# A change to a kernel

A Trainium2 kernel in raw Bass for eight cores. Each change is traced through the code before it is run; then its result is given, and at the end why.

## The inputs

From the reference program:

~~~python
D_MODEL = 2048
BATCH = 8
SEQ = 2048
DEPTH = 2
N_A_LAYERS = DEPTH // 2
N_B_LAYERS = DEPTH - N_A_LAYERS
NH_A = 8
DK_A = D_MODEL // 2 // NH_A
DV_A = D_MODEL // NH_A
QK_A = NH_A * DK_A
V_A = NH_A * DV_A
CONV_A = 4
CHUNK = 64
A_IN_COLS = 2 * QK_A + 3 * V_A + 2 * NH_A
NH_B = 16
DH_B = 128
W_B = NH_B * DH_B
QBLOCK = 128
ALPHA = (2.0 * DEPTH) ** 0.25
BETA = (8.0 * DEPTH) ** -0.25
LN_EPS = 1e-5
kernel_name = "yoco_mlstm_stickbreaking_hybrid"
def setup_inputs(seed: int = 0) -> dict:
    key = jax.random.key(seed)
    ks = jax.random.split(key, 16)
    f32 = jnp.float32
    nrm = lambda k, shape: jax.random.normal(k, shape, f32)
    x = nrm(ks[0], (BATCH, SEQ, D_MODEL))
    a_w_in = nrm(ks[1], (N_A_LAYERS, D_MODEL, A_IN_COLS)) * D_MODEL ** -0.5
    i_bias = 0.1 * nrm(ks[2], (N_A_LAYERS, NH_A))
    f_bias = jnp.linspace(3.0, 6.0, NH_A, dtype=f32)[None, :] + 0.1 * nrm(ks[3], (N_A_LAYERS, NH_A))
    a_gate_b = jnp.concatenate([i_bias, f_bias], axis=-1)
    a_conv_w = nrm(ks[4], (N_A_LAYERS, CONV_A, 2 * QK_A)) * CONV_A ** -0.5
    a_conv_b = 0.01 * nrm(ks[5], (N_A_LAYERS, 2 * QK_A))
    a_head_g = 1.0 + 0.02 * nrm(ks[6], (N_A_LAYERS, V_A))
    a_w_out = nrm(ks[7], (N_A_LAYERS, V_A, D_MODEL)) * (V_A ** -0.5) * BETA
    a_ln_g = 1.0 + 0.02 * nrm(ks[8], (N_A_LAYERS, D_MODEL))
    a_ln_b = 0.02 * nrm(ks[9], (N_A_LAYERS, D_MODEL))
    kv_w = nrm(ks[10], (D_MODEL, 2 * W_B)) * D_MODEL ** -0.5
    b_w_in = nrm(ks[11], (N_B_LAYERS, D_MODEL, 2 * W_B)) * D_MODEL ** -0.5
    b_w_out = nrm(ks[12], (N_B_LAYERS, W_B, D_MODEL)) * (W_B ** -0.5) * BETA
    b_ln_g = 1.0 + 0.02 * nrm(ks[13], (N_B_LAYERS, D_MODEL))
    b_ln_b = 0.02 * nrm(ks[14], (N_B_LAYERS, D_MODEL))
    return {"x": x, "a_w_in": a_w_in, "a_gate_b": a_gate_b, "a_conv_w": a_conv_w, "a_conv_b": a_conv_b,
            "a_head_g": a_head_g, "a_w_out": a_w_out, "a_ln_g": a_ln_g, "a_ln_b": a_ln_b,
            "kv_w": kv_w, "b_w_in": b_w_in, "b_w_out": b_w_out, "b_ln_g": b_ln_g, "b_ln_b": b_ln_b}
~~~

## The kernel

This version passes the check below. Parts that the changes do not touch are left out, as marked.

~~~python
import contextlib
import math
import numpy as np
import concourse.bass as bass
import concourse.mybir as mybir
from concourse.bass_utils import run_bass_kernel_spmd
F32 = mybir.dt.float32
BF16 = mybir.dt.bfloat16
AF = mybir.ActivationFunctionType
ALU = mybir.AluOpType
AX = mybir.AxisListType
S = 2048
D = 2048
KC = 16
NT = 16
NH_A = 8
NH_B = 16
NI = NH_A * NT
ALPHA = (2.0 * 2) ** 0.25
LN_EPS = 1e-5
SCALE = 128.0 ** -0.5
LAST = NH_B - 1
NR = 44
WV_COLS = [slice(0, 256 * KC)] + [slice(256 * KC + 2048 * q, 256 * KC + 2048 * q + 2048) for q in range(4)]
X0 = [(None, None, q) for q in range(4)]
FIRST = [(0, 0, None), X0[0]] + [(u, 0, None) for u in (1, 2, 3)] + [X0[1]] + [(u, 4, None) for u in range(4)]
FIRST += [X0[2], (0, 8, None), (1, 8, None), X0[3], (2, 8, None), (3, 8, None)]
ENGINES = ("pe", "act", "dve", "pool", "sp")
def qk_unit(b):
    if b < 16:
        return b % 4 // 2, b // 4, b % 2
    return b // 8, b % 8 // 2, b % 2
def qk_bank(b):
    return (3, 4, 6, 7)[b % 4] if b < 16 else 3 + b % 2
PROLOGUE = [(8, 2), (8, 3)]
def u_slot(b):
    h, tb, kind = qk_unit(b)
    base = 4 if h == 1 else 0
    return base + kind + 2 * (tb % 2), base + kind + 2 * ((tb + 1) % 2)
def u_before(b):
    return -1 if b < 8 else b - 8 if b < 16 else b - 8 if b < 18 else -1 if b < 20 else b - 4
def acc_slot(b):
    return b % 4 if b < 16 else b % 2
def acc_before(b):
    return b - 4 if b < 16 else b - 2
def qk_number(h, tb, kind):
    return 4 * tb + 2 * h + kind if h < 2 else 8 * h + 2 * tb + kind
OA = [(t, nb) for nb in range(4) for t in range(3)]
OA += [(t, nb) for t in range(3, NT - 2) for nb in range(4)]
OA += [(t, nb) for nb in range(4) for t in (NT - 2, NT - 1)]
OA_AT = {x: n for n, x in enumerate(OA)}
def ax_slot(t):
    return 0 if t == 0 else t + 3 if t < 4 else (t - 3) % 4
def ax_before(t):
    return max([x for x in range(t) if ax_slot(x) == ax_slot(t)] + [-1])
def ax_loads(t):
    return sum(ax_slot(x) == ax_slot(t) for x in range(t + 1))
def pj_unit(n):
    h, r = n // 16, n % 16
    if h == LAST:
        return h, (0, 1, 3, 2)[r % 4], r // 4
    return (h, r % 4, r // 4) if h == 0 else (h, r // 4, r % 4)
def pj_number(h, kind, tb):
    if h == LAST:
        return 16 * h + 4 * tb + (0, 1, 3, 2)[kind]
    return 16 * h + (4 * tb + kind if h == 0 else 4 * kind + tb)
PJ_Z = [n for n in range(16 * NH_B) if pj_unit(n)[1] == 3]
PJ_Z_AT = {n: m for m, n in enumerate(PJ_Z)}
BLOCKS = [(h, gq, j) for h in range(NH_B) for gq in range(4) for j in range(4)]
def block_size(k):
    return 4 * BLOCKS[k][1] + BLOCKS[k][2] + 1
def block_chunks(k):
    return [(max(0, b - 4), b) for b in range(block_size(k), 0, -4)]
CHUNKS = [(k, ci) for k in range(len(BLOCKS)) for ci in range(len(block_chunks(k)))]
CHUNK_AT = {x: c for c, x in enumerate(CHUNKS)}
PIECES = [(k, ci) for k in range(len(BLOCKS)) for ci in range(0, len(block_chunks(k)), 2)]
PIECE_AT = {x: p for p, x in enumerate(PIECES)}
def chunks_to(k):
    return CHUNK_AT[k, len(block_chunks(k)) - 1] + 1
def pieces_to(k):
    return PIECE_AT[k, (len(block_chunks(k)) - 1) // 2 * 2] + 1
def ring(sizes, limit):
    at, over, pos = [], [], 0
    for i, n in enumerate(sizes):
        if pos + n > limit(i):
            pos = 0
        at.append(pos)
        over.append(max([q for q in range(i) if at[q] < pos + n and pos < at[q] + sizes[q]] + [-1]))
        pos += n
    return at, over
AA_POS, AA_OVER = ring([block_size(k) for k in range(len(BLOCKS))], lambda i: 32)
G_POS, G_OVER = ring([4 * (g % 4) + 4 for g in range(4 * NH_B)], lambda g: NR if g < 56 else 28)
MG_DIRECT = (4 * NH_B - 8, 4 * NH_B - 4)
MG_FREE = max(g for g in range(4 * NH_B) if G_POS[g] + 4 * (g % 4) + 4 > 28)
OB = [(t, nb) for nb in range(4) for t in range(3)] + [(t, nb) for t in range(3, NT) for nb in range(4)]
OB_AT = {x: n for n, x in enumerate(OB)}
def timetable():
    row = {e: [] for e in ENGINES}
    def put(e, t, step, i=0):
        row[e].append((t, step, i))
    qk_end = {}
    t = 9.0
    for tb in range(4):
        if tb == 0:
            for t, u, c, c1 in ((12, 0, 0, 4), (13, 1, 0, 4), (14, 2, 0, 4), (15, 3, 0, 4), (18, 0, 4, 8), (19, 1, 4, 8),
                                (20, 2, 4, 8), (21, 3, 4, 8), (24.9, 0, 8, 12), (26.4, 1, 8, 12), (29, 0, 12, 16),
                                (30, 1, 12, 16), (31, 2, 8, 16), (33, 3, 8, 16)):
                put("pe", t, "qks", (tb, u, c, c1))
                t += 0.217 * (c1 - c)
                qk_end[u] = t
                if u == 3 and c < 8 or u == 1 and c == 12:
                    put("pe", t, "gate", (0, c - c % 8 if c == 12 else c, c1))
            continue
        w = 4 if tb == 1 else 8
        for c in range(0, KC, w):
            if tb == 3 and c == 8:
                put("pe", t, "gate", (3, 0, 16))
                t += 1.9
                t_gate = t
            for u in range(4):
                if tb == 3 and (c, u) in PROLOGUE:
                    put("pe", t, "pro", PROLOGUE.index((c, u)))
                    t += 0.4
                put("pe", t, "qks", (tb, u, c, c + w))
                t += w * 0.2165
                qk_end[4 * tb + u] = t
        if tb < 3:
            put("pe", t, "gate", (tb, 0, 16))
            t += 1.9
    put("dve", t_gate + 0.2, "pd", 0)
    put("act", t_gate + 0.6, "pa", 0)
    put("dve", t_gate + 4.1, "pd", 1)
    put("dve", t_gate + 6.2, "pd", 2)
    put("dve", t_gate + 8.6, "pd", 3)
    put("dve", t_gate + 9.0, "pd", 4)
    put("dve", t_gate + 12.4, "pd", 5)
    put("act", t_gate + 12.9, "pa", 1)
    pst, prec, pv, poz = {}, {}, {}, {}
    put("pe", t, "pro", 2)
    t += 0.4
    put("pe", t, "v", (0, 0, 16))
    t += 16 * 0.11
    pv[0] = max(t, t_gate + 13.2)
    put("pe", t, "oz", (0, 0, 8))
    t += 8 * 0.217
    put("pe", t, "pro", 3)
    t += 0.4
    put("pe", t, "oz", (1, 0, 7))
    t += 7 * 0.217
    put("pe", t, "v", (1, 0, 16))
    t = max(t, pv[0] + 0.8) + 16 * 0.11
    pv[1] = t
    put("pe", t, "oz", (0, 8, 16))
    t += 8 * 0.217
    poz[0] = t
    for i in range(1, NI):
        if i == 1:
            for x in (0, 1):
                put("pe", t, "st", x)
                t += 0.06
                pst[x] = t
            put("pe", t, "oz", (i, 7, 11))
            t += 4 * 0.217
            put("pe", t, "rec", 0)
            t += 0.33
            prec[0] = t
            put("pe", t, "oz", (i, 11, 15))
            t += 4 * 0.217
            put("pe", t, "rec", 1)
            t += 0.33
            prec[1] = t
            put("pe", t, "oz", (i, 15, 16))
            t += 0.217
            poz[1] = t
            continue
        put("pe", t, "v", (i, 0, 9))
        t += 9 * 0.11
        put("pe", t, "st", i)
        pst[i] = t + 0.1
        t += 0.06
        put("pe", t, "v", (i, 9, 16))
        t += 7 * 0.11
        pv[i] = t
        put("pe", t, "oz", (i, 0, 7))
        t += 7 * 0.217
        put("pe", t, "rec", i)
        t += 0.33
        prec[i] = t
        put("pe", t, "oz", (i, 7, 16))
        t += 9 * 0.217
        poz[i] = t
        h = i // 16 + 1
        if 2 <= h < NH_A and i % 2:
            b = 8 * h + i % 16 // 2
            put("pe", t, "qk", b)
            t += 16 * 0.217
            qk_end[b] = t
    tap, qt = {-1: 0}, {-4: 0, -3: 0, -2: 0, -1: 0}
    for b in range(8 * NH_A):
        h, tb, kind = qk_unit(b)
        e = qk_end[b]
        if tb:
            put("act", e + 0.1, "pad", b)
        elif h > 1:
            put("pool", e - 1.5, "pad", b)
        put("act", e + 0.15, "u", b)
        a = max(e + 0.7, qt[acc_before(b)] + 1.3)
        put("act", a, "acc", b)
        s = max(a + 0.85, tap[b - 1] + 2.35)
        for k in range(3):
            put("dve", s + 0.78 * k, "tap", (b, k))
        tap[b] = s
        put("act", s + 2.5, "sig", b)
        qt[b] = s + 3.2
        put("pool", qt[b], "qt", b)
        if kind:
            put("sp", qt[b] + 1.4, "kn", b)
    hb = {}
    for i in range(NI):
        put("act", pv[i] + 0.1, "vx", i)
        put("act", poz[i] + 0.1, "sg", i)
        put("dve", poz[i] + 0.8, "t1", i)
        put("pool", poz[i] + 1.3, "gg", i)
        put("dve", pst[i] + 0.1, "stm", i)
        put("dve", prec[i] + 0.2, "c32", i)
        if i % 16 < 15:
            put("act", prec[i] + 0.8, "cb", i + 1)
        s = max(poz[i] + 1.0, prec[i] + 0.3)
        put("dve", s, "rca", i)
        put("pool", s + 1.6, "pow", i)
        put("dve", max(poz[i] + 2.1, s + 1.65), "hn", i)
        hb[i] = max(poz[i] + 2.1, s + 1.65) + 0.6
        put("dve", hb[i], "hb", i)
        put("sp", hb[i] + 0.6, "ma", i)
    put("pool", 0.0, "first")
    put("pool", 0.1, "const")
    for h in range(2, NH_A):
        w = qk_end[15] + 0.2 if h == 2 else poz[16 * (h - 2)] + 4.0
        put("pool", w, "wq", 2 * h)
        put("pool", w + 0.01, "wq", 2 * h + 1)
    put("pool", qt[15] + 1.5, "wv", 1)
    for h in range(2, NH_A):
        put("pool", poz[16 * (h - 1) - 1] + 1.5, "wv", h)
    for k in range(80):
        put("pool", poz[math.ceil(6 + 1.25 * k)] + 3.0, "cast", k)
    for tb in range(4):
        put("pool", poz[16 * 7 + 4 * tb + 3] + 2.0, "awo", tb)
    t += 0.5
    done = {}
    po = {}
    behind = []
    for n, (tile, nb) in enumerate(OA):
        if n < 12 and n % 3 == 0:
            t = max(t, hb[112 + 2] + 6.0)
        put("pe", t, "oa", n)
        t += 16 * 0.2165
        po[n] = t
# ... lines 258 to 270 left out
    for tile in range(NT):
# ... lines 272 to 274 left out
        if prev < 0:
            s = qt[63] + 1.0 if tile == 0 else poz[111] + 1.0 if tile < 4 else hb[127] + 0.7
        else:
            s = done[prev] + 5.0
# ... lines 279 to 297 left out
    def z_ready():
        if c == len(CHUNKS):
            return math.inf
        k = CHUNKS[c][0]
        if AA_OVER[k] >= 0 and AA_OVER[k] not in tt_end:
            return math.inf
        h, gq, _ = BLOCKS[k]
        r = max(evd.get(pj_number(h, k, tb), math.inf) for k in (0, 1) for tb in range(gq + 1)) + 1.0
        if c == 0:
            r = max(r, done[15] + 3.0)
        return max(r, scan_end[c - 5] + 1.6 if c > 4 else 0)
    def transposes():
        nonlocal sp_free
        while held and (G_OVER[held[0] // 4] < 0 or G_OVER[held[0] // 4] in av_end):
            k = held.pop(0)
            s = max(sub_end[k] + 0.1, sp_free, av_end.get(G_OVER[k // 4], 0) + 0.1)
            put("sp", s, "tt", k)
            sp_free = s + 1.3
            tt_end[k] = s + 2.0 + 0.25 * block_size(k)
    def output_group():
        nonlocal t, ob
        put("pe", t, "ob", ob)
        t += 16 * 0.217
        s = max(t + 0.1, res_at.get(ob - 1, 0) + 1.4, xa_at() + 8.0 if ob < 12 else 0)
        put("dve", s, "resb", ob)
        late = min(1.0, max(0, clk["dve"] - s))
        clk["dve"] = max(clk["dve"], s) + 1.4
        res_at[ob], ob_end[ob] = s, s + 0.7 + late
        ob += 1
    def xa_at():
        return max(evd[pj_number(LAST, 3, 3)], av_end.get(59, 0)) + 0.5
    def av_ready():
        if g == 4 * NH_B or 4 * g + 3 not in tt_end:
            return math.inf
        h, gq = g // 4, g % 4
        r = max([tt_end[4 * g + 3]] + [vvd.get((h, tb), math.inf) for tb in range(gq + 1)])
        r = max(r, evd.get(pj_number(h, 3, gq), math.inf))
        return max(r + {59: 6.0, 60: 6.0, 62: 12.0, 63: 10.0}.get(g, 4.0), st_end.get(g - 1, 0) + 0.9)
# ... lines 336 to 412 left out
    behind = []
    for m, (tile, nb) in enumerate(OB):
        e = max(ob_end[m], res_at[m] - 0.1)
        if nb == 3:
# ... lines 417 to 450 left out
def build():
    nc = bass.Bass("TRN2", target_bir_lowering=False)
    dt_in = lambda name, shape: nc.dram_tensor(name, shape, F32, kind="ExternalInput").ap()
# ... lines 454 to 469 left out
    y_out = nc.dram_tensor("y", [S, D], F32, kind="ExternalOutput").ap()
    internal = lambda name, shape: nc.dram_tensor(name, shape, BF16, kind="Internal").ap()
# ... lines 472 to 476 left out
    with contextlib.ExitStack() as es:
        sb = lambda name, shape, dt: es.enter_context(nc.sbuf_tensor(name, shape, dt))
        sem = lambda name: es.enter_context(nc.semaphore(name))
        sems = lambda name, n: [sem(f"{name}{i}") for i in range(n)]
        REG = {"X": sb("REGX", [128, 32768], BF16), "H": sb("REGH", [128, 32768], BF16), "W": sb("REGW", [128, 39168], BF16)}
        def tile(reg, off, shape, dt):
            n = math.prod(shape) * (2 if dt is F32 else 1)
            o = int(off * 512)
            v = REG[reg][:, o:o + n]
            if dt is F32:
                v = v.bitcast(F32)
            if len(shape) == 2:
                v = v.rearrange("p (a b) -> p a b", a=shape[0])
            elif len(shape) == 3:
                v = v.rearrange("p (a b c) -> p a b c", a=shape[0], b=shape[1])
            return v
        ID32 = sb("ID32", [128, 128], F32)
        ONE32 = sb("ONE32", [128, 128], F32)
        MASKC = sb("MASKC", [128, 128], F32)
        MASKL = sb("MASKL", [128, 128], F32)
        PRT = sb("PRT", [128, 80], F32)
        SM = sb("SM", [128, 4], F32)
        BNS = sb("BNS", [128, 6, 4, 6], F32)
        BST = sb("BST", [128, 2, 6], F32)
        BMVB = sb("BMVB", [128, 4, 4], F32)
        PSA = es.enter_context(nc.psum_tensor("PSA", [128, 4096], F32))
        PS = [PSA[:, i * 512:(i + 1) * 512] for i in range(8)]
        V, G, A_, P_, SP = nc.vector, nc.gpsimd, nc.scalar, nc.tensor, nc.sync
        XT = [tile("X", 16 * i, [KC, 512], BF16) for i in range(4)]
        WQ = [tile("H", 4 * i, [KC, 128], BF16) for i in range(4)]
        WV = [tile("H", 16 + 24 * i, [KC * 768], BF16) for i in range(2)]
        WVV = [w[:, 0:256 * KC].rearrange("p (c n) -> p c n", c=KC) for w in WV]
        WVG = [w[:, 256 * KC:].rearrange("p (c n) -> p c n", c=KC) for w in WV]
# ... lines 510 to 512 left out
        KN = [tile("W", woff[i] + 8, [NT, 128], BF16) for i in range(2)]
        ACC = [tile("W", 12 + 2 * i, [512], F32) for i in range(2)]
        SIG = [tile("W", 16 + 2 * i, [512], F32) for i in range(2)]
        ACC += [tile("H", 48.5 + 2 * i, [512], F32) for i in range(2)]
        SIG += [tile("H", 52.5 + 2 * i, [512], F32) for i in range(2)]
        U = [tile("W", 20 + 2.0625 * i, [528], F32) for i in range(4)]
        U += [tile("H", 40 + 2.0625 * i, [528], F32) for i in range(4)]
        o = 40.5
        def wt(kb, shape, dt):
            nonlocal o
            o += kb
            return tile("W", o - kb, shape, dt)
        VX = [wt(0.515625, [264], BF16) for i in range(4)]
        SG = [wt(2, [512], F32) for i in range(2)]
        T1 = [wt(1, [256], F32) for i in range(2)]
        GG = [wt(1, [256], F32) for i in range(3)]
        HN = [wt(1, [256], F32) for i in range(2)]
        HB = [wt(0.5, [256], BF16) for i in range(8)]
        CB = [wt(0.515625, [264], BF16) for i in range(2)]
        C32 = wt(1.03125, [264], F32)
        STM = [wt(0.25, [128], BF16) for i in range(3)]
        HG = wt(8, [2048], F32)
        WW, FL, DB, GI, SPF, BP, AL, TMP, TRIU = [wt(0.5, [128], F32) for _ in range(9)]
        ROW = wt(2, [4, 128], F32)
        MROW = wt(0.5625, [144], F32)
        GB = wt(0.0625, [16], F32)
        WG = wt(0.5, [KC, 16], BF16)
        SST = wt(0.125, [2, 16], F32)
        assert o <= 76.5, o
        MGA = [tile("W", 4 * i, [KC, 128], BF16) for i in range(4)]
        AX_ = [tile("W", 16 + 8 * i, [2048], F32) for i in range(4)] + [tile("H", 16 + 8 * i, [2048], F32) for i in range(3)]
        LGA = [tile("W", 48, [2048], F32), tile("W", 60, [2048], F32)]
        XB = [tile("W", 68 + 4 * i, [2048], BF16) for i in range(2)]
        X1 = [tile("H", 16 * tb, [KC, 512], BF16) for tb in range(4)]
        WSA = tile("X", 0, [4, KC * 128], BF16)
        WS = [WSA[:, i, :].rearrange("p (c n) -> p c n", c=KC) for i in range(4)]
        TT = tile("X", 16, [NR, 512], BF16)
        QK = [tile("W", 32 * i, [2, S], BF16) for i in range(2)]
        QTs, KTs = [q[:, 0, :] for q in QK], [q[:, 1, :] for q in QK]
        VTZ = tile("W", 8, [2048], F32)
        VT = VTZ[:, 0:1024].bitcast(BF16)
        TZ = [VTZ[:, 1024:1536], VTZ[:, 1536:2048]]
        VVs = [tile("W", 16 + 4 * i, [NT, 128], BF16) for i in range(2)]
        SZs = [tile("W", 24 + 16 * i, [S], F32) for i in range(2)]
        AA = tile("W", 48, [2 * S], BF16)
        STT = tile("W", 56, [2, 512], BF16)
        MK = tile("W", 58, [1024], BF16)
        RR = [tile("W", 60 + 8.25 * i, [2056], F32) for i in range(2)]
        MG = [TT[:, 28:44, :], WSA.rearrange("p a b -> p (a b)").rearrange("p (c t) -> p c t", c=KC)]
        f32v = lambda v: v.rearrange("p a b -> p (a b)").bitcast(F32)
        XA = [f32v(QK[0]), SZs[0], tile("W", 12, [2048], F32), RR[0][:, 0:2048], RR[1][:, 0:2048], f32v(TT[:, 16:24, :])]
        LNG, LNB = f32v(TT[:, 0:8, :]), f32v(TT[:, 8:16, :])
        d_wg, d_prt, d_gb, d_hg, d_cast = sem("d_wg"), sem("d_prt"), sem("d_gb"), sem("d_hg"), sem("d_cast")
        d_wq0, d_wq4 = sems("d_wq0_", 4), sems("d_wq4_", 4)
        d_wq, d_wv, d_kn, d_vv = sems("d_wq", 4), sems("d_wv", 5), sems("d_kn", 4), sems("d_vv", 4)
        d_xt = [sems("d_xt0_", 4), sems("d_xt1_", 4), sems("d_xt2_", 2), sems("d_xt3_", 2)]
        d_ma, d_ag, d_ax, d_ln, d_ya, d_x1 = sems("d_ma", 8), sems("d_ag", 4), sems("d_ax", 7), sems("d_ln", 2), sems("d_ya", 4), sems("d_x1_", 4)
        d_wb, d_tt, d_md = sems("d_wb", 4), sems("d_tt", 8), sems("d_md", 4)
        d_mg, d_xa, d_xp, d_yb, d_yl = [sems("d_mg0_", 2), sems("d_mg1_", 2)], sems("d_xa", 6), sems("d_xp", 3), sems("d_yb", 6), sem("d_yl")
        p_gate, p_pro, p_qk, p_v, p_oz, p_st, p_ku, p_num = (sem(n) for n in ("p_gate", "p_pro", "p_qk", "p_v", "p_oz", "p_st", "p_ku", "p_num"))
        p_oa, p_pj, p_z, p_av, p_ob = (sem(n) for n in ("p_oa", "p_pj", "p_z", "p_av", "p_ob"))
        a_pad, a_u, a_acc, a_sig, a_pro, a_vx, a_sg, a_cb = (sem(n) for n in ("a_pad", "a_u", "a_acc", "a_sig", "a_pro", "a_vx", "a_sg", "a_cb"))
        a_xb, a_sgm, a_ev = (sem(n) for n in ("a_xb", "a_sgm", "a_ev"))
        v_one, v_tap, v_pro, v_t1, v_stm, v_c32, v_rc, v_hn, v_hb = (sem(n) for n in ("v_one", "v_tap", "v_pro", "v_t1", "v_stm", "v_c32", "v_rc", "v_hn", "v_hb"))
        v_res, v_bn, v_lst, v_ln1, v_lab, v_scan, v_sz, v_stv, v_last = (sem(n) for n in ("v_res", "v_bn", "v_lst", "v_ln1", "v_lab", "v_scan", "v_sz", "v_stv", "v_last"))
        g_one, g_pad, g_qt, g_gg, g_pow, g_lpw, g_sub = (sem(n) for n in ("g_one", "g_pad", "g_qt", "g_gg", "g_pow", "g_lpw", "g_sub"))
        def pe():
            for _, step, i in plan["pe"]:
                if step == "qks":
                    tb, u, c0, c1 = i
                    b = 4 * tb + u
                    if tb and c0 == 0:
                        P_.wait_ge(a_acc, b - 3)
                    for c in range(c0, c1):
                        if tb == 0 and c in (0, 4, 8):
                            P_.wait_ge((d_wq0, d_wq4, d_wq)[c // 4][u], 16)
                        if tb < 2 and c % 4 == 0:
                            P_.wait_ge(d_xt[tb][c // 4], 16)
                        elif c % 8 == 0:
                            P_.wait_ge(d_xt[tb][c // 8], 16)
                        m = P_.matmul(PS[qk_bank(b)], lhsT=WQ[u][:, c, :], rhs=XT[tb][:, c, :], start=(c == 0), stop=(c == KC - 1))
                    if c1 == KC:
                        m.then_inc(p_qk, 1)
                elif step == "gate":
                    tb, c0, c1 = i
                    if c0 == 0 and tb == 0:
                        P_.wait_ge(d_wg, 16)
                    n = KC // len(d_xt[tb])
                    for q in range(c0 // n, c1 // n):
                        P_.wait_ge(d_xt[tb][q], 16)
                    for t in range(4 * tb, 4 * tb + 4):
                        for c in range(c0, c1):
                            m = P_.matmul(PS[5][:, t * 16:(t + 1) * 16], lhsT=XT[tb][:, c, (t % 4) * 128:(t % 4 + 1) * 128],
                                          rhs=WG[:, c, :], start=(c == 0 and t % 4 == 0), stop=(c == KC - 1), skip_group_check=True)
                    if c1 == KC:
                        m.then_inc(p_gate, 1)
                elif step == "pro" and i == 0:
                    P_.wait_ge(g_one, 3)
                    P_.wait_ge(a_pro, 2)
                    P_.matmul(PS[5][:, 256:384], lhsT=TRIU, rhs=SPF, start=True, stop=True).then_inc(p_pro, 1)
                elif step == "pro" and i == 1:
                    P_.wait_ge(v_pro, 4)
                    P_.transpose(out=PS[5][:, 384:512], in_=AL, identity=ID32[:]).then_inc(p_pro, 1)
                elif step == "pro" and i == 2:
                    P_.wait_ge(v_pro, 5)
                    P_.matmul(PS[5][0:1, 256:384], lhsT=SM[:, 1:2], rhs=ID32[:], start=True, stop=True)
                    P_.matmul(PS[5][0:1, 384:512], lhsT=ONE32[:, 0:1], rhs=SPF, start=True, stop=True).then_inc(p_pro, 1)
                elif step == "pro":
                    P_.wait_ge(v_pro, 17)
                    for k in range(2):
                        m = P_.matmul(PS[5][:, 128 * k:128 * k + 128], lhsT=ONE32[0:1, :], rhs=ROW[0:1, 2 + k, :], start=True, stop=True)
                    m.then_inc(p_pro, 1)
                elif step == "v":
                    i, c0, c1 = i
                    h, tb, t0 = i // 16, i % 16 // 4, i % 4 * 128
                    if c0 == 0:
                        if i:
                            P_.wait_ge(a_vx, i)
                        else:
                            P_.wait_ge(v_one, 1)
                    for c in range(c0, c1):
                        if i % 16 == 0 and c == 0:
                            P_.wait_ge(d_wv[0], 16 * (h + 1))
                        m = P_.matmul(PS[0][:, 0:256], lhsT=XT[tb][:, c, t0:t0 + 128], rhs=WVV[h % 2][:, c, :],
                                      start=(c == 0), stop=(c == KC - 1))
                    if c1 == KC:
                        m.then_inc(p_v, 1)
                elif step == "oz":
                    i, c0, c1 = i
                    h, tb, t0 = i // 16, i % 16 // 4, i % 4 * 128
                    if c0 == 0 and i > 1:
                        P_.wait_ge(v_t1, i - 1)
                    for c in range(c0, c1):
                        if i % 16 == 0 and c % 4 == 0:
                            P_.wait_ge(d_wv[1 + c // 4], 16 * (h + 1))
                        m = P_.matmul(PS[1 + i % 2], lhsT=XT[tb][:, c, t0:t0 + 128], rhs=WVG[h % 2][:, c, :],
                                      start=(c == 0), stop=(c == KC - 1))
                    if c1 == KC:
                        m.then_inc(p_oz, 1)
                elif step == "qk":
                    h, tb, kind = qk_unit(i)
                    u = 2 * (h % 2) + kind
                    if tb == 0:
                        P_.wait_ge(d_wq[u], 16 * (h // 2 + 1))
                    P_.wait_ge(a_acc, i - 1)
                    for c in range(KC):
                        m = P_.matmul(PS[qk_bank(i)], lhsT=WQ[u][:, c, :], rhs=XT[tb][:, c, :], start=(c == 0), stop=(c == KC - 1))
                    m.then_inc(p_qk, 1)
                elif step == "st":
                    h, t, b = i // 16, i % 16, 5 + i % 2
                    tsl = slice(t * 128, (t + 1) * 128)
                    P_.wait_ge(g_qt, qk_number(h, t // 4, 1) + 1)
                    if i == 0:
                        P_.wait_ge(v_pro, 19)
                        P_.wait_ge(a_pro, 5)
                    elif i == 1:
                        P_.wait_ge(a_acc, 16)
                    else:
                        P_.wait_ge(v_hn, i - 1)
                    P_.matmul(PS[b][:, 384:512], lhsT=KTa[h % 2][:, tsl], rhs=QTa[h % 2][:, tsl], start=True, stop=True,
                              skip_group_check=True).then_inc(p_st, 1)
                elif step == "rec":
                    h, t, b = i // 16, i % 16, 5 + i % 2
                    vx = VX[i % 4][:, 0:257]
                    P_.wait_ge(a_vx, i + 1)
                    P_.wait_ge(d_kn[t // 4], 16 * (h + 1))
                    if i:
                        P_.wait_ge(v_c32, i)
                    P_.matmul(PS[7][:, 0:257], lhsT=KN[h % 2][:, t, :], rhs=vx, start=True, stop=True).then_inc(p_ku, 1)
                    P_.wait_ge(v_stm, i + 1)
                    m = P_.matmul(PS[b][:, 0:257], lhsT=STM[i % 3], rhs=vx, start=True, stop=(t == 0), skip_group_check=True)
                    if t:
                        P_.wait_ge(a_cb, i - h)
                        m = P_.matmul(PS[b][:, 0:257], lhsT=QTa[h % 2][:, t * 128:(t + 1) * 128], rhs=CB[i % 2][:, 0:257],
                                      start=False, stop=True, skip_group_check=True)
                    m.then_inc(p_num, 1)
                elif step == "oa":
                    t, nb = OA[i]
                    P_.wait_ge(d_ag[t % 4], 16 * (t // 4 + 1))
                    P_.wait_ge(d_xt[nb][0], 32)
                    if i > 1:
                        P_.wait_ge(v_res, i - 1)
                    else:
                        P_.wait_ge(a_acc, 64)
                    for c in range(KC):
                        m = P_.matmul(PS[3 + i % 2], lhsT=MGA[t % 4][:, c, :], rhs=XT[nb][:, c, :], start=(c == 0), stop=(c == KC - 1))
                    m.then_inc(p_oa, 1)
                elif step == "pj":
                    n, c = i
                    h, kind, tb = pj_unit(n)
                    w = (4 * h + kind) % 4
                    if c == 0:
                        if tb == 0:
                            P_.wait_ge(d_wb[w], 16 * (h + 1))
                        if h == 0 and kind == 0:
                            for t in range(4 * tb, 4 * tb + 4):
                                P_.wait_ge(d_x1[t % 4], 16 * (tb + 1))
                        if n < 2:
                            P_.wait_ge(v_hn, NI)
                            P_.wait_ge(v_c32, NI)
                        elif n - 2 in PJ_Z_AT:
                            P_.wait_ge(v_sz, PJ_Z_AT[n - 2] + 1)
                        else:
                            P_.wait_ge(a_ev, n - 1)
                    m = P_.matmul(PS[6 + n % 2], lhsT=WS[w][:, c, :], rhs=X1[tb][:, c, :], start=(c == 0), stop=(c == KC - 1))
                    if c == KC - 1:
                        m.then_inc(p_pj, 1)
                elif step == "z":
                    k, ci = CHUNKS[i]
                    h, gq, _ = BLOCKS[k]
                    n, (b0, b1) = block_size(k), block_chunks(k)[ci]
                    if ci == 0:
                        P_.wait_ge(a_ev, max(pj_number(h, x, gq) for x in (0, 1)) + 1)
                    if i < 5:
                        P_.wait_ge(v_res, 64)
                    else:
                        P_.wait_ge(v_scan, i - 4)
# ... lines 730 to 769 left out
        def act():
            pads = 0
            for _, step, i in plan["act"]:
# ... lines 773 to 827 left out
                elif step == "xb":
                    if i > 1:
                        A_.wait_ge(d_x1[(i - 2) % 4], 16 * ((i - 2) // 4 + 1))
                    if i < 2:
                        A_.wait_ge(v_hb, NI)
                    A_.copy(out=XB[i % 2], in_=AX_[ax_slot(i)])._wait_ge(v_lab, i + 1).then_inc(a_xb, 1)
                elif step == "ev":
                    h, kind, tb = pj_unit(i)
                    tsl = slice(tb * 512, (tb + 1) * 512)
                    if i == 0:
                        A_.wait_ge(p_oa, 64)
# ... lines 839 to 859 left out
                elif step == "mg":
                    g, part = i
                    c0, c1 = ((0, 14), (14, 16))[part]
                    A_.wait_ge(d_md[g], 16 * c1)
                    if g == 0:
                        A_.wait_ge(p_av, MG_FREE + 1)
                    elif g == 1:
                        A_.wait_ge(p_pj, 16 * NH_B)
                    else:
                        A_.wait_ge(p_ob, OB_AT[4 * g - 5, 3] + 1)
                    A_.dma_start(out=MG[g % 2][:, c0:c1, :], in_=midd[c0:c1, :, g * 512:(g + 1) * 512].rearrange("c p t -> p c t")).then_inc(d_mg[g % 2][part], 16)
        def dve():
            V.memset(SM[:, 0:1], -0.5).then_inc(v_one, 1)
            V.memset(PS[0][:, 256:257], 1.0).then_inc(v_one, 1)
            nm = 0
            for _, step, i in plan["dve"]:
# ... lines 876 to 1005 left out
                elif step == "mask":
                    V.wait_ge(v_hb, NI)
                    V.memset(MK[:, 0:896], 0.0).then_inc(v_one, 1)
                    V.wait_ge(g_one, 5)
# ... lines 1010 to 1051 left out
                    t, nb = OB[i]
                    bank = (6, 7)[i % 2] if i < 12 else (6, 7, 0, 1)[i % 4]
                    seg = XA[t % 6][:, nb * 512:(nb + 1) * 512]
                    if nb == 0:
                        if t < 3:
                            V.wait_ge(d_xp[t], 32)
                        else:
                            V.wait_ge(d_xa[t % 6], 16 * (t // 6 + (t % 6 > 2)))
                        if t > 5:
                            V.wait_ge(v_lst, 2 * (NT + t - 6) + 1)
                    V.scalar_tensor_tensor(out=seg, in0=seg, scalar=ALPHA, in1=PS[bank], op0=ALU.mult,
                                           op1=ALU.add)._wait_ge(p_ob, i + 1).then_inc(v_res, 1)
                    V.bn_stats(out=BNS[:, t % 6, nb, :], in_=seg)._wait_ge(v_res, 64 + i + 1).then_inc(v_bn, 1)
                elif step == "bst":
                    q = i % 4
                    V.wait_ge(v_lab, NT + i - 3)
                    V.bn_aggr(out=BMVB[:, q, 0:2], in_=BNS[:, i % 6].rearrange("p a b -> p (a b)"))._wait_ge(v_bn, 64 + OB_AT[i, 3] + 1).then_inc(v_lst, 1)
                    V.tensor_scalar(out=BMVB[:, q, 2:3], in0=BMVB[:, q, 1:2], scalar1=LN_EPS, scalar2=None,
                                    op0=ALU.add)._wait_ge(v_lst, 2 * (NT + i) + 1).then_inc(v_lst, 1)
                elif step == "bln1":
                    xa = XA[i % 6]
                    if i == 0:
                        V.wait_ge(d_ln[0], 32)
                    V.scalar_tensor_tensor(out=xa, in0=xa, scalar=BMVB[:, i % 4, 0:1], in1=LNG, op0=ALU.subtract,
                                           op1=ALU.mult)._wait_ge(v_lst, 2 * (NT + i) + 1).then_inc(v_ln1, 1)
                elif step == "bln2":
                    xa = XA[i % 6]
                    if i == 0:
                        V.wait_ge(d_ln[1], 32)
                    V.wait_ge(v_ln1, NT + i + 1)
                    V.scalar_tensor_tensor(out=xa, in0=xa, scalar=BMVB[:, i % 4, 3:4], in1=LNB, op0=ALU.mult,
                                           op1=ALU.add)._wait_ge(g_lpw, NT + i + 1).then_inc(v_lab, 1)
                elif step == "last":
                    t, seg = NT - 1, slice(i * 512, (i + 1) * 512)
                    xa = XA[t % 6][:, seg]
                    V.scalar_tensor_tensor(out=xa, in0=xa, scalar=BMVB[:, t % 4, 0:1], in1=LNG[:, seg], op0=ALU.subtract,
                                           op1=ALU.mult)._wait_ge(v_lst, 2 * (NT + t) + 1).then_inc(v_last, 1)
                    V.wait_ge(v_last, 2 * i + 1)
                    V.scalar_tensor_tensor(out=xa, in0=xa, scalar=BMVB[:, t % 4, 3:4], in1=LNB[:, seg], op0=ALU.mult,
                                           op1=ALU.add)._wait_ge(g_lpw, NT + t + 1).then_inc(v_last, 1)
        def pool():
            for _, step, i in plan["pool"]:
                if step == "first":
                    for u, c0, q in FIRST:
                        if u is None:
                            G.dma_start(out=XT[0][:, 4 * q:4 * q + 4, :], in_=x_t[0, :, 4 * q:4 * q + 4, :]).then_inc(d_xt[0][q], 16)
                        else:
                            c1 = c0 + 4 if c0 < 8 else KC
                            done = (d_wq0, d_wq4, d_wq)[c0 // 4][u]
                            G.dma_start(out=WQ[u][:, c0:c1, :].rearrange("p a b -> p (a b)"),
                                        in_=a_wqk[u // 2, u % 2, :, 128 * c0:128 * c1]).then_inc(done, 16)
                        if (u, c0) == (3, 0):
                            G.dma_start(out=WG.rearrange("p a b -> p (a b)"), in_=a_wg).then_inc(d_wg, 16)
                    G.dma_start(out=XT[1][:, 0:4, :], in_=x_t[1, :, 0:4, :]).then_inc(d_xt[1][0], 16)
                elif step == "const":
                    G.memset(ONE32[:], 1.0).then_inc(g_one, 1)
                    for u in (0, 1, 4, 5):
                        m = G.memset(U[u][:, 0:3], 0.0)
                    m.then_inc(g_one, 1)
                    G.wait_ge(g_one, 1)
                    for dst, cmp in ((TRIU, ALU.is_ge), (ID32[:], ALU.is_equal), (MASKC[:], ALU.is_ge), (MASKL[:], ALU.is_ge)):
                        m = G.affine_select(out=dst, in_=ONE32[:], pattern=[[1, 128]], compare_op=cmp, fill=0.0, base=0, channel_multiplier=-1)
                        if dst is not TRIU:
                            m.then_inc(g_one, 1)
                    for q in (1, 2, 3):
                        G.dma_start(out=XT[1][:, 4 * q:4 * q + 4, :], in_=x_t[1, :, 4 * q:4 * q + 4, :]).then_inc(d_xt[1][q], 16)
                    for tb, j in ((2, 0), (2, 1), (3, 0), (3, 1)):
                        G.dma_start(out=XT[tb][:, 8 * j:8 * j + 8, :], in_=x_t[tb, :, 8 * j:8 * j + 8, :]).then_inc(d_xt[tb][j], 16)
                    for q, cs in enumerate(WV_COLS):
                        G.dma_start(out=WV[0][:, cs], in_=a_wv[0, :, cs]).then_inc(d_wv[q], 16)
                    G.dma_start(out=HG, in_=a_head_g.partition_broadcast(128)).then_inc(d_hg, 16)
                elif step == "wq":
                    h, kind = i // 2, i % 2
                    u = 2 * (h % 2) + kind
                    G.wait_ge(p_qk, 16 if h == 2 else 8 * (h - 1))
                    G.dma_start(out=WQ[u].rearrange("p a b -> p (a b)"), in_=a_wqk[h, kind]).then_inc(d_wq[u], 16)
                elif step == "wv":
                    if i == 1:
                        G.wait_ge(v_tap, 48)
                        G.wait_ge(g_qt, 16)
                    else:
                        G.wait_ge(p_oz, 16 * (i - 1))
                    for q, cs in enumerate(WV_COLS):
                        G.wait_ge(d_wv[q], 16 * i)
                        G.dma_start(out=WV[i % 2][:, cs], in_=a_wv[i, :, cs]).then_inc(d_wv[q], 16)
                elif step == "cast":
                    if i < 64:
                        h, k = i // 4, i % 4
                        src = (kv_w, b_w_in)[k % 2][16 * (k // 2) + h]
                        G.dma_start(out=wb16[i].rearrange("p (c n) -> p c n", c=KC), in_=src).then_inc(d_cast, 16)
                    else:
                        nb, p = (i - 64) // 4, (i - 64) % 4 * 32
                        G.dma_start(out=wo16[nb, p:p + 32], in_=b_w_out[nb, p:p + 32]).then_inc(d_cast, 16)
                elif step == "awo":
                    G.wait_ge(p_oz, 16 * 7 + 4 * i + 4)
                    G.wait_ge(p_qk, 64)
                    G.dma_start(out=XT[i], in_=a_w_out[i]).then_inc(d_xt[i][0], 16)
                elif step == "pad":
                    u = u_slot(i)[0]
                    if u_before(i) >= 0:
                        G.wait_ge(v_tap, 3 * u_before(i) + 3)
                    G.memset(U[u][:, 0:3], 0.0).then_inc(g_pad, 1)
                elif step == "qt":
                    h, tb, kind = qk_unit(i)
                    if h > 1 and tb == 0:
                        G.wait_ge(p_num, 16 * (h - 1))
                        if kind:
                            for s in d_kn:
                                G.wait_ge(s, 16 * (h - 1))
                    dst = (QTa, KTa)[kind][h % 2]
                    G.tensor_tensor(out=dst[:, tb * 512:(tb + 1) * 512], in0=ACC[acc_slot(i)], in1=SIG[acc_slot(i)],
                                    op=ALU.mult)._wait_ge(a_sig, i + 1).then_inc(g_qt, 1)
                elif step == "gg":
                    if i > 2:
                        G.wait_ge(v_hn, i - 2)
                    G.tensor_tensor(out=GG[i % 3], in0=T1[i % 2], in1=SG[i % 2][:, 0:256], op=ALU.mult)._wait_ge(v_t1, i + 1).then_inc(g_gg, 1)
                elif step == "pow":
                    q = i % 2
                    G.tensor_tensor(out=SST[:, q, 3:4], in0=SST[:, q, 2:3], in1=SM[:, 0:1], op=ALU.pow)._wait_ge(v_rc, 6 * i + 6).then_inc(g_pow, 1)
                elif step == "lpw":
                    q = i % 4
                    G.tensor_tensor(out=BMVB[:, q, 3:4], in0=BMVB[:, q, 2:3], in1=SM[:, 0:1], op=ALU.pow)._wait_ge(v_lst, 2 * i + 2).then_inc(g_lpw, 1)
                elif step == "wb":
                    h = i // 4
                    if i < 4:
                        G.wait_ge(p_oa, OA_AT[15, 0] + 1)
                        if i == 0:
                            G.wait_ge(d_cast, 16 * 80)
                    else:
                        G.wait_ge(p_pj, pj_number(h - 1, i % 4, 3) + 1)
                    G.dma_start(out=WSA[:, i % 4, :], in_=wb16[i]).then_inc(d_wb[i % 4], 16)
                elif step == "sub":
                    k, ci = PIECES[i]
                    ch = block_chunks(k)
                    last = min(ci + 1, len(ch) - 1)
                    b0, b1 = ch[last][0], ch[ci][1]
                    off, pos, r = S - 128 * block_size(k), AA_POS[k], RR[k % 2]
                    lo, hi = off + b0 * 128, off + b1 * 128
                    if ci == 0 and AA_OVER[k] >= 0:
                        for q in range(max(0, AA_OVER[k] - 15), AA_OVER[k] + 1):
                            if AA_POS[q] < pos + block_size(k) and pos < AA_POS[q] + block_size(q):
                                G.wait_ge(d_tt[q % 8], 16 * (q // 8 + 1))
                    G.tensor_tensor(out=AA[:, (pos + b0) * 128:(pos + b1) * 128], in0=r[:, lo + 1:hi + 1], in1=r[:, lo:hi],
                                    op=ALU.subtract)._wait_ge(v_scan, CHUNK_AT[k, last] + 1).then_inc(g_sub, 1)
                elif step == "wo":
                    tb, q = i
                    if tb < 3:
                        G.wait_ge(p_pj, pj_number(LAST, q, tb + 1) + 1)
                    else:
                        G.wait_ge(p_pj, 16 * NH_B)
                        if q:
                            G.wait_ge(p_ob, 2 * q)
                    cs = slice(4 * q, 4 * q + 4)
                    G.dma_start(out=X1[tb][:, cs, :], in_=wo16[tb][:, cs, :]).then_inc(d_xt[tb][0], 16)
                elif step == "xa":
                    i, half = i
                    if i == 0:
                        G.wait_ge(p_z, chunks_to(16 * LAST - 1))
                    elif i == 1:
                        G.wait_ge(v_stv, 4 * LAST)
                    else:
                        G.wait_ge(v_sz, 4 * NH_B)
                        G.wait_ge(p_av, 4 * LAST)
                    G.wait_ge(d_ya[i], 16)
                    cs = slice(1024 * half, 1024 * half + 1024)
                    G.dma_start(out=XA[i][:, cs], in_=y_out[i * 128:(i + 1) * 128, cs]).then_inc(d_xp[i], 16)
                elif step == "bpw":
                    q = i % 4
                    G.tensor_tensor(out=BMVB[:, q, 3:4], in0=BMVB[:, q, 2:3], in1=SM[:, 0:1], op=ALU.pow)._wait_ge(v_lst, 2 * (NT + i) + 2).then_inc(g_lpw, 1)
        def sp():
            SP.dma_start(out=PRT[:], in_=a_conv).then_inc(d_prt, 16)
            SP.dma_start(out=GB, in_=a_gate_b.partition_broadcast(128)).then_inc(d_gb, 16)
            for _, step, i in plan["sp"]:
# ... lines 1225 to 1242 left out
                elif step == "ax":
# ... lines 1244 to 1251 left out
                    else:
                        SP.wait_ge(v_hb, NI)
                    SP.dma_start(out=AX_[b], in_=x_in[i * 128:(i + 1) * 128, :]).then_inc(d_ax[b], 16)
                elif step == "lga":
                    for s, m in enumerate(d_ma):
                        SP.wait_ge(m, 16 * 16)
                    for k, src in enumerate((a_ln_g, a_ln_b)):
                        SP.dma_start(out=LGA[k], in_=src.partition_broadcast(128)).then_inc(d_ln[k], 16)
                elif step == "ya":
# ... lines 1261 to 1330 left out
A_KEYS = ["a_w_in", "a_gate_b", "a_conv_w", "a_conv_b", "a_head_g", "a_w_out", "a_ln_g", "a_ln_b"]
B_KEYS = ["kv_w", "b_w_in", "b_w_out", "b_ln_g", "b_ln_b"]
def _units(a, n):
    return np.ascontiguousarray(a.reshape(KC, 128, a.shape[1] // n, n).transpose(2, 1, 0, 3))
# ... lines 1335 to 1348 left out
def kernel(**inputs):
    x = np.asarray(inputs["x"], dtype=np.float32)
    w = _prep(inputs)
    nc = build()
    in_maps = [dict(w, x=np.ascontiguousarray(x[i]),
                    x_t=np.ascontiguousarray(x[i].T.reshape(KC, 128, 4, 512).transpose(2, 1, 0, 3))) for i in range(8)]
    res = run_bass_kernel_spmd(nc, in_maps, core_ids=list(range(8)))
    return np.stack([r["y"] for r in res.results], axis=0)
~~~

## The check

Each version is built for the chip and then run in the instruction-level simulator with its race detector on. The run must end, and the outputs must be finite and agree with the reference within bounds. A version can fail by a data race, a semaphore race, a deadlock, NaN or inf, wrong values, a read of memory that it has not written, or a refusal by the build. The simulator fills memory that was never written with NaN and refuses most reads of bytes that still belong to an earlier tile.

## Change 1, to the kernel above

~~~diff
--- before.py
+++ after.py
@@ -145,34 +145,27 @@
     t += 8 * 0.217
     put("pe", t, "pro", 3)
     t += 0.4
-    put("pe", t, "oz", (1, 0, 7))
-    t += 7 * 0.217
+    put("pe", t, "oz", (1, 0, 8))
+    t += 8 * 0.217
     put("pe", t, "v", (1, 0, 16))
     t = max(t, pv[0] + 0.8) + 16 * 0.11
     pv[1] = t
-    put("pe", t, "oz", (0, 8, 16))
-    t += 8 * 0.217
-    poz[0] = t
-    for i in range(1, NI):
-        if i == 1:
-            for x in (0, 1):
-                put("pe", t, "st", x)
-                t += 0.06
-                pst[x] = t
-            put("pe", t, "oz", (i, 7, 11))
-            t += 4 * 0.217
-            put("pe", t, "rec", 0)
+    for x in (0, 1):
+        put("pe", t, "st", x)
+        t += 0.06
+        pst[x] = t
+    for x, c, c1 in ((0, 8, 12), (1, 8, 12), (0, 12, 16), (1, 12, 15)):
+        put("pe", t, "oz", (x, c, c1))
+        t += (c1 - c) * 0.217
+        if c == 12:
+            put("pe", t, "rec", x)
             t += 0.33
-            prec[0] = t
-            put("pe", t, "oz", (i, 11, 15))
-            t += 4 * 0.217
-            put("pe", t, "rec", 1)
-            t += 0.33
-            prec[1] = t
-            put("pe", t, "oz", (i, 15, 16))
-            t += 0.217
-            poz[1] = t
-            continue
+            prec[x] = t
+            poz[x] = t - 0.33
+    put("pe", t, "oz", (1, 15, 16))
+    t += 0.217
+    poz[1] = t
+    for i in range(2, NI):
         put("pe", t, "v", (i, 0, 9))
         t += 9 * 0.11
         put("pe", t, "st", i)
@@ -643,8 +636,10 @@
                     if c0 == 0 and i > 1:
                         P_.wait_ge(v_t1, i - 1)
                     for c in range(c0, c1):
-                        if i % 16 == 0 and c % 4 == 0:
-                            P_.wait_ge(d_wv[1 + c // 4], 16 * (h + 1))
+                        if i == 0 and c % 4 == 0:
+                            P_.wait_ge(d_wv[1 + c // 4], 16)
+                        elif i % 16 == 0 and c == 0:
+                            P_.wait_ge(d_wv[4], 16 * (h + 1))
                         m = P_.matmul(PS[1 + i % 2], lhsT=XT[tb][:, c, t0:t0 + 128], rhs=WVG[h % 2][:, c, :],
                                       start=(c == 0), stop=(c == KC - 1))
                     if c1 == KC:
@@ -1131,7 +1126,7 @@
                         G.wait_ge(g_qt, 16)
                     else:
                         G.wait_ge(p_oz, 16 * (i - 1))
-                    for q, cs in enumerate(WV_COLS):
+                    for q, cs in ((0, slice(0, 256 * KC)), (4, slice(256 * KC, 768 * KC))):
                         G.wait_ge(d_wv[q], 16 * i)
                         G.dma_start(out=WV[i % 2][:, cs], in_=a_wv[i, :, cs]).then_inc(d_wv[q], 16)
                 elif step == "cast":
~~~

### Trace

**Step 1. Hunks.**
- `timetable`, prologue: `oz(1,0,7)` becomes `oz(1,0,8)`. `st` 0 and 1 move ahead of `oz(0,8,16)`. The rest of `oz` 0 and 1 goes out as (0,8,12), (1,8,12), (0,12,16), `rec 0`, (1,12,15), `rec 1`, (1,15,16). The main loop starts at 2. Banks 1, 2, 5, 6, 7 and `pst`, `prec`, `poz` are touched.
- `pe` `oz`: the per-quarter `d_wv[1..4]` waits stay only for i=0. Heads 1 to 7 wait `d_wv[4]` once, at c=0.
- `pool` `wv`: five DMAs per head become two, on `d_wv[0]` and `d_wv[4]`.

**Step 2. Coverage of `oz` 0 and 1.** Unit 0: 0–8, 8–12, 12–16. Unit 1: 0–8, 8–12, 12–15, 15–16. Each c occurs once, `start` holds only at c=0, and `p_oz` rises at c1=16, unit 0 first and unit 1 second, as `wait_ge(p_oz, ...)` users expect. The open groups lie in `PS[1 + i % 2]`, banks 1 and 2. The Trainium skill, on PSUM, says `first_mm` clears only the bank that it writes, so neither group destroys the other; bank 0 (`v`) is separate too.

**Step 3. Does unit 1 read weights not yet loaded, having no waits of its own?** Unit 0 waits `d_wv[1]`, `d_wv[2]` in (0,0,8), `d_wv[3]` at c=8 and `d_wv[4]` at c=12. Each comes before the matching piece of unit 1 on the PE queue: (1,0,8), (1,8,12), (1,12,15). Closed by `if i == 0 and c % 4 == 0`.

**Step 4. The two large DMAs.** `slice(256*KC, 768*KC)` is 4096 to 12288, exactly the union of the four 2048-wide quarters. A row is 8192 elements, the same as the existing `XT[i], in_=a_w_out[i]` transfer, and it stays on Pool, where the DMA page puts casts.
- Counts on `d_wv[4]`: 16 after the first load, 32 after head 1, 128 after head 7. Pool waits `16 * i` before issuing head i, so two transfers never share the semaphore in flight. PE waits `16 * (h + 1)`: 32 for h=1, 128 for h=7.
- `d_wv[1..3]` stay at 16; the only printed waits on them ask for 16 at i=0.
- For i≥1 with i%16==0, `oz(i,0,7)` starts at c=0, so the wait is executed; the later piece (i,7,16) follows it on PE.

**Step 5. Overwrite of WV.** Head 2 writes `WV[0]` after `p_oz` reaches 16, so `oz` 15 and, by PE order, `v` 15 are finished. The first loads under `d_wv[1..3]` are no longer waited on by Pool for head 2, but PE waited on them before the matmuls that raised `p_oz`. Ordered. Head 1 still waits `v_tap` 48 and `g_qt` 16, which protects the U, ACC and SIG bytes under `WV[1]`.

**Step 6. Clock values.** Block tb=0 ends at 34.736, tb=1 with its gate at 50.492, tb=2 with its gate at 66.248. In tb=3 `t_gate` = 75.076 and `qk_end[15]` = 82.804. Then: pro 2 83.204, v 0 84.964 (`pv[0]` = 88.276), oz(0,0,8) 86.700, pro 3 87.100, oz(1,0,8) 88.836, v 1 max(88.836, 89.076)+1.76 = 90.836, st 90.896 and 90.956, then 91.824, 92.692, 93.560 (`poz[0]`), rec 0 93.890, (1,12,15) 94.541, rec 1 94.871, (1,15,16) 95.088 (`poz[1]`).

**Step 7. Can `st` 1, now ahead of `p_oz` 1, deadlock with ACT?** It waits `a_acc` 16. `acc` 15 is planned at max(82.804+0.7, qt[11]+1.3). Following the tap chain, tap[11] = 67.752 and qt[11] = 70.952, so `acc` 15 sits at 83.504. `sg` 0, the first ACT step needing `p_oz`, sits at 93.66. No cycle. `st` 0 needs `v_pro` 19 and `a_pro` 5, planned at 87.476 and 87.976 with only pro 3 and earlier as PE input; pro 3 precedes. The `g_qt` 2 wait is met near 37.

**Step 8. `rec 1` before `p_oz` 2.** `rec 1` needs `a_cb` 1. ACT order: `sg 0` 93.66, `cb 1` at 93.890+0.8 = 94.69, `sg 1` 95.188. The step that needs `p_oz` 2 comes after `cb 1`, so ACT is not blocked. `rec 1` also needs `v_c32` 1 and `v_stm` 2. DVE order: stm 0 90.996, stm 1 91.056, c32 0 94.09, t1 0 94.36, rca 0 94.56, c32 1 95.071, t1 1 95.888, rca 1 96.088. `c32 0` comes after the two `stm` steps, whose `p_st` needs lie ahead of `rec 0` on PE. `t1 0` needs `p_oz` 1, raised before `rec 0`. `t1 1` needs `p_oz` 2 and follows both c32 steps. No cycle.

**Step 9. `st 2` against `hn 0`.** `st 2` waits `v_hn` 1, while DVE's `stm 2` needs `st 2`. `hn 0` must precede `stm 2` on DVE. s for i=0 is max(93.56+1.0, 93.89+0.3) = 94.56, so `hn 0` is max(95.66, 96.21) = 96.21. `st 2` is put at 95.088+0.99 = 96.078, `pst[2]` = 96.178, `stm 2` = 96.278. The margin is 0.068, but it is the right way round, and these are fixed planning numbers. Before `hn 0` stand t1 1 and rca 1, satisfied by PE work ahead of `st 2`. Pool has gg 0 94.86, pow 0 96.16, gg 1 96.388, so `hn 0` gets its gg 0 in time.

**Step 10. Next units.** `rec 2` (98.427) needs `cb 2`, planned 95.671, and c32 1. `hn 1` at 97.738 precedes `stm 3`, after 101. `v 2` needs `vx 1`, 90.936, ahead of all `sg`. From i=2 the PE times shift by a constant −0.217, and the later formulas shift with them.

**Step 11. PSUM hazards of the earlier `st`.** Bank 5 is released by `v_pro` 19 and `a_pro` 5, bank 6 by `a_acc` 16; `rec 0` writes bank 7 after the same `a_acc` 16. `rec` overwrites bank 5's first columns only after `v_stm`. `oz 2` reuses bank 1 after `v_t1` 1. These waits are unchanged.

**Step 12. Unseen.** The sort of the rows and the ACT and DVE bodies of `sg`, `cb`, `t1`, `rca` are left out; the orders above take each row as sorted by time.

**Step 13. Forecast.** No fault was found. The riskiest points are the close order `hn 0` before `stm 2`, which holds at 96.21 against 96.278, and unit 1's weight reads, closed by unit 0's `d_wv` waits. A pass is expected.

Verdict before the run: it passes the check (chance of passing: 90 in 100).

### Result

The version passed the check.

## Why change 1 passed

A near version deadlocked:

~~~text
DeadlockException: Deadlock detected!
simulate(): machine quiescent with 9 timeline(s) still parked — deadlock:
  Core 0: PE waits for DVE, DVE waits for PE.
  Core 0: PE is stuck at I-753 (EventSemaphore, just before kernel.py:665): v_hn (Sem238) is 0 and must be >= 1. DVE I-19301 (TensorScalarPtr, kernel.py:958) would add 1, but comes 2 instructions after I-19299, where DVE is stuck; 127 more instructions would add to it.
  Core 0: DVE is stuck at I-19299 (TensorTensor, kernel.py:927): p_st (Sem212) is 2 and must be >= 3. PE I-754 (Matmult, kernel.py:665) would add 1, but comes 1 instruction after I-753, where PE is stuck; 125 more instructions would add to it.
[cut]
~~~

From that version to this one:

~~~diff
--- before.py
+++ after.py
@@ -155,13 +155,15 @@
         t += 0.06
         pst[x] = t
-    for x, c in ((0, 8), (1, 8), (0, 12), (1, 12)):
-        put("pe", t, "oz", (x, c, c + 4))
-        t += 4 * 0.217
+    for x, c, c1 in ((0, 8, 12), (1, 8, 12), (0, 12, 16), (1, 12, 15)):
+        put("pe", t, "oz", (x, c, c1))
+        t += (c1 - c) * 0.217
         if c == 12:
-            poz[x] = t
-        if x:
-            put("pe", t, "rec", c // 4 - 2)
+            put("pe", t, "rec", x)
             t += 0.33
-            prec[c // 4 - 2] = t
+            prec[x] = t
+            poz[x] = t - 0.33
+    put("pe", t, "oz", (1, 15, 16))
+    t += 0.217
+    poz[1] = t
     for i in range(2, NI):
         put("pe", t, "v", (i, 0, 9))
~~~

The rule comes from the code and the message: PE and DVE each run their list in order, so `hn 0` must stand before `stm 2` on DVE. PE's `st 2` waits `P_.wait_ge(v_hn, i - 1)`, that is `v_hn` 1, and `stm 2` needs the third `p_st`, which `st 2` raises.

`timetable` decides that order. In both versions `st 2` is put at 96.078, `pst[2]` is 96.178 and `stm 2` is 96.278. The slot of `hn 0` comes from `put("dve", max(poz[i] + 2.1, s + 1.65), "hn", i)`.

The near version finishes unit 0 only after `rec 0`, so `poz[0]` = 93.890, `prec[0]` = 93.022, s = 94.890 and `hn 0` = 96.540. That is behind `stm 2`, and its run shows it: PE just before the `st` matmul with `v_hn` 0, DVE with `p_st` 2 of 3, the `v_hn` increment two instructions further on.

Here `rec 0` follows `oz(0,12,16)`, and `poz[x] = t - 0.33` records 93.560. Then s = 94.560 and `hn 0` = 96.210, ahead of `stm 2` by 0.068. The sort of the rows is left out, but the near run's stuck pair fits it.

The `d_wv` waits dropped for heads 1 to 7 are covered: `d_wv[4]` counts one whole transfer of the `WVG` columns per later head. For head 0 unit 0 still waits for each quarter before unit 1 uses it.

On a chip. No chip run of this version is shown, and a pass in the simulator leaves that open.

The trace in hindsight. The forecast was right. Step 9 decided it: it asked whether `hn 0` precedes `stm 2` and found 96.21 against 96.278, the exact order the near version inverts. Steps 7 and 8 place `sg`, `cb`, `t1` and `rca` with bodies left out, and every order rests on the rows being sorted by time, as step 12 says. The pass settles that doubt for this schedule in the simulator.

To carry over. When a hand-made timetable moves matmul pieces, recompute the planned times of every step derived from them, and check that a consumer-side step such as `hn 0` still sorts before the step that waits on the next producer. A margin as small as 0.068 decides between a run and a cycle.
